# A change to a kernel

A Trainium2 kernel in raw Bass. Each change is traced through the code before it is run; then its result is given, and at the end why.

## The inputs

From the reference program:

~~~python
D_MODEL = 1024
BATCH = 1
SEQ = 256
DEPTH = 1
MOBA_HEAD_DIM = 64
MOBA_HEADS = (D_MODEL // 2) // MOBA_HEAD_DIM
MOBA_WIDTH = MOBA_HEADS * MOBA_HEAD_DIM
MOBA_BLOCK = 256
MOBA_TOPK = 3
Q_BLOCK = 128
GLA_HEADS = 4
GLA_VAL_DIM = (D_MODEL // 2) // GLA_HEADS
GLA_KEY_DIM = GLA_VAL_DIM // 2
GLA_VWIDTH = GLA_HEADS * GLA_VAL_DIM
GLA_KWIDTH = GLA_HEADS * GLA_KEY_DIM
GLA_GATE_RANK = 16
GLA_GATE_TAU = 16.0
GLA_CHUNK = 64
MIX_WIDTH = MOBA_WIDTH + GLA_VWIDTH
IN_COLS = 3 * MOBA_WIDTH + 2 * GLA_KWIDTH + 2 * GLA_VWIDTH + GLA_GATE_RANK
D_FF = 256 * ((8 * D_MODEL // 3 + 255) // 256)
CONV_WIDTH = 3
ROPE_THETA = 10000.0
EPS = 1e-6
MIX_WIDTH_2 = 256
CONV_K = 3
GMLP_GROUPS = 4
GMLP_CHUNK = 128
HEAD_DIM = 64
SB_HEADS = MIX_WIDTH_2 // HEAD_DIM
FOX_HEADS = MIX_WIDTH_2 // HEAD_DIM
N_BRANCH = 4
FFN_HIDDEN = -(-8 * D_MODEL // (3 * 256)) * 256
N_IN = sum(IN_SPLIT_SIZES)
_drawn_inputs = setup_inputs
def setup_inputs(seed=0):
    out = dict(first_inputs(seed))
    for name, value in second_inputs(seed + 1).items():
        if name != "x":
            out[name + "_2"] = value
    return out
def setup_inputs(seed=0):
    import zlib
    import numpy as np
    out = dict(_drawn_inputs(seed))
    spreads = {}
    factors = {'gla_norm_g': 4.744,
     'ffn_norm_g': 3.013,
     'conv_b': 3.082,
     'gmlp_ln_g_2': 5.066,
     'gmlp_ln_b_2': 22.05,
     'fox_q_norm_g_2': 7.994,
     'fox_k_norm_g_2': 8.0,
     'b_spatial_2': 2.783,
     'norm_ffn_g_2': 2.798}
    for name, (base, spread) in spreads.items():
        noise = np.random.default_rng([zlib.crc32(name.encode()), seed]).standard_normal(out[name].shape)
        drawn = base * np.exp(spread * noise) if base else spread * noise
        out[name] = __import__('jax').numpy.asarray(drawn.astype(out[name].dtype))
    for name, factor in factors.items():
        out[name] = (out[name] * factor).astype(out[name].dtype)
    return out
~~~

## The kernel

This version passes the check below. Parts that the changes do not touch are left out, as marked.

~~~python
from contextlib import ExitStack
import numpy as np
import concourse.bass as bass
from concourse import mybir
ALU = mybir.AluOpType
ACT = mybir.ActivationFunctionType
F32 = mybir.dt.float32
F32R = mybir.dt.float32r
AX_X = mybir.AxisListType.X
P = 128
T = 256
TT = T // P
D = 1024
# ... lines 14 to 32 left out
OUT1_BANKS = (0, 1, 3, 4)
SPLIT = 3
IN1 = ["gq", "gk", "mq0", "mk0", "mq1", "mk1", "mv0", "mv1", "gv0", "gv1", "gr0", "gr1"]
# ... lines 36 to 41 stand in the diff
             + [f"{x}{f}" for f in (FF - 2, FF - 1) for x in "gv"] + [f"d{f}" for f in range(FF - 3, FF)])
WARM = 8
TILED = {1: [("ffn1", "g0")], 3: [("ffn2", "g0")]}
FFN_PAIRS = (FF - 3) // 2 - 1
MERGE = [x for m in range(4) for x in ([f"l2_{m}", f"l3_{m}", f"m{m}"] + ([f"o{m - 1}"] if m else []))] + ["o3"]
STREAM = ([("in1", n) for n in IN1] + [("out1", n) for n in OUT1] + [("ffn1", n) for n in FFN_ORDER]
          + [("in2", n) for n in IN2] + [("in2", n) for n in EARLY]
          + [("mix2", n) for n in MERGE] + [("ffn2", n) for n in FFN_ORDER])
NS = len(STREAM)
AT = {key: i for i, key in enumerate(STREAM)}
GLA_LEVELS = [0, 128, 64, 32, 16, 8, 4, 2, 1]
LEVEL_SLAB = {n: max(2, i + 1) for i, n in enumerate(GLA_LEVELS)}
# ... lines 54 to 77 left out
SM_W = 128
def build(nc, x_in, slabs_in, vec_in, cst_in, out):
    with ExitStack() as ctx:
# ... lines 81 to 95 left out
        smh = sb("smh", [P, KT, SM_W], F32R)
# ... lines 97 to 102 left out
        arena = sb("arena", [P, arena_w])
# ... lines 104 to 118 left out
        def V(name):
            a, b = V_LAY[name]
            return vec[:, a:b]
# ... lines 122 to 134 left out
        S = {}
        def s(name):
            if name not in S:
                S[name] = sem(name)
            return S[name]
# ... lines 140 to 165 left out
        def tenant(name, bank, gives_back=1):
            filled, freed = sum(n > 0 for n in tenants[bank]), sum(tenants[bank])
            tenants[bank].append(gives_back)
            lease[name] = (bank, filled + 1, freed, gives_back)
        def bank(name):
            return ps[:, lease[name][0], :]
        def full(name):
            return bank_full[lease[name][0]], lease[name][1]
        def fills(name):
            return bank_full[lease[name][0]], 1
        def frees(name):
            return bank_free[lease[name][0]], 1
        def given_back(name):
            b, _, before, gives_back = lease[name]
            return bank_free[b], before + gives_back
# ... lines 181 to 208 left out
        for q in range(6):
            tenant(f"n1_{q}", (2, 5, 6, 7, 3, 4)[q], 2 if q < 4 else 4)
        for tt in range(TT):
            tenant(f"rows1_0_{tt}", tt)
        FREE = {"ffn1": 1, "ffn2": 1}
        ffn_lease = {}
        def ffn_tenants(k):
            for q in range(4):
                tenant(f"{k}_acc{q}", q, 0)
            ffn_lease[k] = [(sum(n > 0 for n in tenants[4 + b]), sum(tenants[4 + b])) for b in range(4)]
            for f in range(FF):
                for j in range(2):
                    tenants[4 + 2 * j].append(FREE[k])
# ... lines 222 to 230 stand in the diff
            tenant(f"sr{hh}", 5)
        tenant("so", 4)
        tenant("fqs", 2)
        tenant("fks", 3)
        for hh in range(FOX_H):
            tenant(f"fs{hh}", 2 + hh % 2)
            tenant(f"ft{hh}", 5)
        tenant("fo", 7)
        for i, n in enumerate(EARLY):
            for c in range(2):
                tenant(f"{n}_{c}", (1, 4, 0)[(2 * i + c) % 3])
        tenant("gm", 6)
# ... lines 243 to 278 left out
        proj_used = {"out1": sem("proj_used1"), "mix2": sem("proj_used2")}
        def consumed(n, i=None):
            stage, name = STREAM[n]
            for norm, slabs in TILED.items():
                if (stage, name) in slabs:
                    return full(f"rows{norm}_{slabs.index((stage, name))}_1")
            for started, (first, _) in enumerate(VALUE_PAIRS):
                if (stage, name) == ("in1", first):
                    return s("pair_started"), started + 1
            if stage in FREE:
                f = int(name[1:])
                if name[0] == "d":
                    return down_used[stage], f + 1 if i is None else f + 1 + 2 * i
                return hidden_full(stage, f, "gv".index(name[0]), i)
            if stage == "out1":
                return proj_used[stage], OUT1.index(name) + 1
            if stage == "mix2" and name[0] == "o":
# ... lines 296 to 302 stand in the diff
            return full(name)
        def piece(at, *shape):
            n = int(np.prod(shape))
            assert at + n <= arena_w, (at, shape)
            v = arena[:, at:at + n]
            if len(shape) == 1:
                return v
            names = "abcd"[:len(shape)]
            return v.rearrange(f"p ({' '.join(names)}) -> p {' '.join(names)}", **dict(zip(names, shape)))
# ... lines 312 to 343 left out
        cc, xc, yv = (piece(4096 + 512 * j, 2, T) for j in range(3))
        cbT = piece(7168, 2, T)
        zs, ea, Lt = ([piece(at + 384 * j, 384) for j in range(2)] for at in (0, 768, 1536))
        wt = [piece(at, 384) for at in (2304, 2688, 8704, 14592)]
        fsq = [piece(3072 + 512 * j, 2, T) for j in range(2)]
# ... lines 349 to 354 stand in the diff
        uT, vt = piece(11264, 2, T), piece(11776, TT, 256)
        vn = piece(12288, TT, 256)
        frs = [piece(12800, 2, T), piece(13312, 2, T)]
# ... lines 358 to 363 left out
        mh_all, ml_all = (t[:, :, :].rearrange("p k c -> p (k c)")[:, 0:1024].rearrange("p (a b) -> p a b", a=4)
                          for t in (smh, sml))
# ... lines 366 to 369 left out
        def small_half(t, j):
            return t[:, :, :].rearrange("p k c -> p (k c)")[:, 512 * j:512 * j + 512]
# ... lines 372 to 383 left out
        def level_halves(t, i):
            L = GLA_LEVELS[1 + i]
# ... lines 386 to 438 left out
        def _(pool):
            me = Chain("pool_step")
            def inverse_roots(n, tt):
                total = stat(n, 8 * tt + (5 if n == 2 else 1))
                if tt == 0 and n != 2:
                    pool.wait_ge(s("squares_made"), squares_until(n, tt))
                    pool.tensor_scalar(stat(n, 2), stat(n, 0), EPS, None, ALU.add).then_inc(s("eps_added"), 1)
# ... lines 446 to 465 left out
            pool.memset(smh[:, :, :].bitcast(F32), 0.0).then_inc(s("small_zero"), 1)
# ... lines 467 to 470 left out
            for i, L in enumerate(GLA_LEVELS[1:]):
                if i == 0:
                    continue
                if i >= 2:
                    pool.wait_ge(*full(f"lev{GLA_LEVELS[i - 1]}_1"))
# ... lines 476 to 490 left out
            pool.tensor_tensor(gains, V("fg").rearrange("p (k c) -> p k c", k=KT),
                               ident.unsqueeze(1).broadcast_to([P, KT, P]), ALU.mult).then_inc(s("gains_spread"), 1)
            pool.wait_ge(s("gated"), 4)
            me.step(pool, pool.tensor_tensor(fg2, V("fg"), V("fg"), ALU.mult))
            pool.wait_ge(s("gated"), 5)
            pool.tensor_scalar(fg2, fg2, EPS, None, ALU.add).then_inc(s("gains_squared"), 1)
            for tt in range(TT):
                inverse_roots(2, tt)
            residual_roots()
            pool.wait_ge(*given_back("v"))
# ... lines 501 to 506 stand in the diff
            for tt in range(TT):
                inverse_roots(3, tt)
        @block.scalar
        def _(act):
            me = Chain("act_step")
            def rnd(n, i=None):
                act.wait_ge(raw_full[n % RAW], 16 * (n // RAW + 1) if i is None else 16 * (n // RAW + 1) + i * 32)
                if n >= SPLIT:
                    act.wait_ge(*consumed(n - SPLIT, i))
                if n == AT[("in2", "fv")]:
                    slot = forget_slot(hiw_slots, n)
                    act.activation(slot[:, :, 0:SLAB_W], raw[:, n % RAW, :].rearrange("p (k c) -> p k c", k=KT), ACT.Copy)
                    act.activation(slot[:, :, SLAB_W:], small_columns(GATE_RANK, 8), ACT.Copy).then_inc(hi_made, 1)
                    return
                act.activation(hiw[:, n % SPLIT, :], raw[:, n % RAW, :], ACT.Copy).then_inc(hi_made, 1)
# ... lines 522 to 533 left out
            def first_turned():
                for kt in range(0, KT, 2):
                    act.wait_ge(*full(f"n0_{kt // 2}"))
                    act.activation(xhi[:, kt, :], bank(f"n0_{kt // 2}")[:, kt % 2 * T:(kt % 2 + 1) * T], ACT.Copy,
                                   scale=V("ng0")[:, kt:kt + 1]).then_inc(s("xhi_made"), 1)
# ... lines 539 to 546 left out
            def tile_turned(n, tt):
                for kt in range(KT):
                    name, k = turned_at(n, tt, kt)
                    if k == 0:
                        act.wait_ge(*full(name))
                    act.activation(xhi[:, kt, tt * P:(tt + 1) * P], bank(name)[:, k * P:(k + 1) * P], ACT.Copy,
                                   scale=V(f"ng{n}")[:, kt:kt + 1]).then_inc(s("xhi_made"), 1)
            def rows_out(n, i, tt):
                name = f"rows{n}_{i}_{tt}"
                act.wait_ge(*full(name))
                act.activation(rows_of[n][i][:, tt, :], bank(name)[:, 0:256], ACT.Copy).then_inc(*frees(name))
            def evacuate(name, dst, func=ACT.Copy, scale=1.0):
                act.wait_ge(*full(name))
                src = bank(name)
                if len(dst.shape) == 3:
                    src = src.rearrange("p (a b) -> p a b", a=dst.shape[1])
                return act.activation(dst, src, func, scale=scale).then_inc(*frees(name))
# ... lines 564 to 569 left out
            act.activation(row_half(hiw[:, 0, :], 0), row_half(raw[:, 0, :], 0), ACT.Copy).then_inc(s("half_hi"), 1)
            act.wait_ge(raw_full[0], 16)
            act.activation(row_half(hiw[:, 0, :], 1), row_half(raw[:, 0, :], 1), ACT.Copy).then_inc(hi_made, 1)
# ... lines 573 to 576 left out
            act.wait_ge(*full("z"))
            for c in range(2):
                act.activation(zb[:, c, :], bank("z")[:, c * T:(c + 1) * T], ACT.Identity,
                               bias=V("bgate")[:, c:c + 1]).then_inc(*frees("z"))
# ... lines 581 to 588 left out
            def diag01():
                for par in range(2):
                    act.wait_ge(*full(f"lev128_{par}"))
                    act.activation(Aoff[:, par], bank(f"lev128_{par}")[:, 0:256].rearrange(
                        "p (a b) -> p a b", a=2), ACT.Copy).then_inc(*frees(f"lev128_{par}"))
            def softmax_head(hh, pre, pex):
                act.wait_ge(s("max_made"), hh + 1)
                c = 48 + 8 * (hh % 2)
                if hh >= 2:
                    act.wait_ge(*full(turned_name(hh - 2)))
                act.activation(pex[hh % 2][:, 0:128], bank(f"{pre}{hh % 8}")[:, 0:128], ACT.Exp, scale=SCALE,
                               bias=st[:, c:c + 1], accum_out=st[:, c + 2:c + 3]).then_inc(s("exp_made"), 1)
                act.activation(pex[hh % 2][:, 128:384], bank(f"{pre}{hh % 8}")[:, 128:384], ACT.Exp, scale=SCALE,
                               bias=st[:, c + 1:c + 2], accum_out=st[:, c + 3:c + 4])\
                   .then_inc(*frees(f"{pre}{hh % 8}"))
            def turned_name(hh):
                return f"mt{hh}" if hh < 8 else f"ft{hh - 8}"
            def turned_probs(hh, pt):
                name = turned_name(hh)
                act.wait_ge(*full(name))
                if 4 <= hh < 8:
                    act.wait_ge(*pv_done(hh - 4))
                act.activation(pt[hh % 4], bank(name)[:, 0:384], ACT.Copy).then_inc(*frees(name))
            def head_out(name, chunk):
                act.wait_ge(*full(name))
                act.activation(yhi[:, chunk, :], bank(name)[:, 0:T], ACT.Copy).then_inc(s("head_hi"), 1)
            def four_heads_out(name, chunk):
                act.wait_ge(*full(name))
                act.activation(pair_of(yhi, chunk), bank(name), ACT.Copy).then_inc(s("head_hi"), 1)
            def gla_log(j):
                act.wait_ge(*full(f"gs{j}"))
                act.activation(orr[j], bank(f"gs{j}").rearrange("p (a b) -> p a b", a=2), ACT.Ln,
                               scale=1.0 / GLA_V, bias=eps).then_inc(*frees(f"gs{j}"))
# ... lines 622 to 624 left out
            def gla_hi(j):
                act.wait_ge(s("gy_made"), j + 1)
                act.activation(yhi[:, 4 + 2 * j:6 + 2 * j, :], orr[j], ACT.Copy).then_inc(s("gy_hi"), 1)
# ... lines 628 to 633 left out
            for k in range(2, 12):
# ... lines 635 to 645 left out
                if k == 10:
                    for j in range(2):
                        act.wait_ge(*full(f"go{j}"))
                        act.activation(osq[j], bank(f"go{j}").rearrange("p (a b) -> p a b", a=2),
                                       ACT.Square).then_inc(s("o_sq"), 1)
# ... lines 651 to 692 left out
            def ffn_step(k, f, i=None):
                splits = ffn_splits(k, f)
                par = f % 2
                for j in range(2):
                    for n in splits[j]:
                        rnd(n, i)
                    if i is None and f == 0 and j == 0:
                        act.wait_ge(*hidden_full(k, 0, 0))
                        act.activation((hid if k == "ffn1" else up)[0][0], ps[:, 4, :].rearrange("p (a b) -> p a b", a=2),
                                       ACT.Copy).then_inc(hidden_free(k, 0, 0)[0], 1)
# ... lines 703 to 727 left out
            def last_tap2s():
                act.wait_ge(*hidden_full("ffn1", FF - 1, 1))
                for c in range(2):
                    ch = NCH // 2 + 2 * (FF - 1) + c
                    act.activation(yb[0][:, 2 + c, :], last_hidden(c), ACT.Identity,
                                   scale=V("cw")[:, 2 * NCH + ch:2 * NCH + ch + 1],
                                   bias=V("cb")[:, ch:ch + 1]).then_inc(s("tap2"), 1)
            def silu_1(f, i=None):
                par = f % 2
                act.wait_ge(s("conv_made"), 4 * f + 2 if i is None else 4 * f + 2 + 8 * i)
                act.activation(sil[par], yb[par][:, 0:2, :].rearrange("p a b -> p (a b)"),
                               ACT.Silu).then_inc(s("silu_made"), 1)
            def y_high(k, f, i=None):
# ... lines 741 to 743 left out
                else:
                    act.wait_ge(s("gated" if k == "ffn1" else "gated2"), f + 1 if i is None else f + 1 + 2 * i)
                if f >= 2:
                    act.wait_ge(down_used[k], f - 1 if i is None else f - 1 + 2 * i)
                act.activation(yhi[:, 2 * par:2 * par + 2, :].rearrange("p a b -> p (a b)"), gt[par],
                               ACT.Copy).then_inc(s(f"g_hi_{k}"), 1)
# ... lines 750 to 789 left out
            def y_hi(k, chunk, src, wait):
                act.wait_ge(*wait)
                act.activation(yhi[:, chunk:chunk + 2, :], src, ACT.Copy).then_inc(s(f"y_hi{k}"), 1)
# ... lines 793 to 797 left out
                me.step(act, act.activation(ea[i % 2], ea[i % 2], ACT.Exp, scale=-1.0))
                act.activation(ea[i % 2], ea[i % 2], ACT.Ln, bias=1.0).then_inc(s("stick_ln"), 1)
            def stick_b(i):
# ... lines 801 to 810 stand in the diff
                    act.activation(frs[j], bank(n).rearrange("p (a b) -> p a b", a=2), ACT.Ln,
# ... lines 812 to 817 stand in the diff
                    act.wait_ge(*full(f"fv{tt}"))
                    act.activation(forget_rows[:, tt, :].rearrange("p (g c) -> p g c", g=4)[:, :, 0:2],
                                   bank(f"fv{tt}")[:, SLAB_W:FORGET_W].rearrange("p (g c) -> p g c", g=4), ACT.Copy)\
                       .then_inc(s("forget_columns"), 1)
                for tt in range(TT):
                    act.activation(fv[:, tt, :], bank(f"fv{tt}")[:, 0:SLAB_W], ACT.Copy).then_inc(*frees(f"fv{tt}"))
            def forget_biased():
                act.wait_ge(*full("f"))
                act.activation(fz, bank("f")[:, 0:T], ACT.Identity, bias=V("bf")).then_inc(*frees("f"))
            def forget_gates():
                act.wait_ge(*given_back("f"))
                me.step(act, act.activation(lsa, fz, ACT.Abs))
                me.step(act, act.activation(lse, lsa, ACT.Exp, scale=-1.0))
# ... lines 831 to 846 stand in the diff
                if k == 6:
                    forget_biased()
                if k == 7:
# ... lines 850 to 852 left out
                if k == 8:
                    act.wait_ge(*given_back("cx"))
                    for c in range(2):
                        act.activation(yv[:, c, :], xc[:, c, :], ACT.Copy,
                                       scale=V("wc2")[:, 4 + c:5 + c]).then_inc(s("yv_tap"), 1)
# ... lines 858 to 861 left out
                if 10 <= k <= 13:
                    softmax_head(8 + k - 10, "fs", pex2)
                if k == 15:
# ... lines 865 to 871 stand in the diff
                                       accum_out=st[:, 42 + tt:43 + tt]).then_inc(s("v_gelu"), 1)
            y_hi("b", 2, vt, (s("yb_made"), 1))
            base = AT[("mix2", "l2_0")]
# ... lines 875 to 881 left out
            for m in range(4):
# ... lines 883 to 893 left out
                if m >= 2:
                    act.wait_ge(proj_used["mix2"], m - 1)
                act.activation(merged(smh, m), macc[m % 2], ACT.Copy).then_inc(s("merged_hi"), 1)
# ... lines 897 to 908 left out
        def _(dve):
            me = Chain("dve_step")
            def res(n, i=None):
                dve.wait_ge(hi_made, n + 1 if i is None else n + 1 + 6 * i)
# ... lines 913 to 939 left out
            def first_turned():
                for kt in range(KT):
                    if kt % 2:
                        dve.wait_ge(s("odd_made"), kt // 2 + 1)
                    dve.scalar_tensor_tensor(
                        out=xlo[:, kt, :], in0=bank(f"n0_{kt // 2}")[:, kt % 2 * T:(kt % 2 + 1) * T],
                        scalar=V("ng0")[:, kt:kt + 1], in1=xhi[:, kt, :].bitcast(F32), op0=ALU.mult,
                        op1=ALU.subtract).then_inc(*frees(f"n0_{kt // 2}"))
            def quarter(n, q, used):
                dve.wait_ge(*(used if q == 3 else (s("quarter_out"), 3 * (n - 1) + q + 1)))
                dst = h[:, q // 2, q % 2 * 512:(q % 2 + 1) * 512]
                acc = OUT1_BANKS[q] if n == 1 else q
                dve.tensor_tensor(dst, ps[:, acc, :], dst, ALU.add).then_inc(s("h_made"), 1)
# ... lines 953 to 966 left out
            def weighted_sum(tt, nh):
# ... lines 968 to 972 left out
                dve.tensor_tensor_reduce(junk_two, squared[:, tt, nh, :], fg2[:, nh * 512:(nh + 1) * 512], 1.0,
                                         stat(2, 8 * tt + 4) if nh else EPS * EPS,
                                         ALU.mult, ALU.add, stat(2, 8 * tt + 4 + nh)).then_inc(s("half_summed"), 1)
# ... lines 976 to 983 left out
            def tile_turned(n, tt, kts):
                for kt in kts:
# ... lines 986 to 989 left out
                    dve.scalar_tensor_tensor(
                        out=xlo[:, kt, t_], in0=bank(name)[:, k * P:(k + 1) * P],
                        scalar=V(f"ng{n}")[:, kt:kt + 1], in1=xhi[:, kt, t_].bitcast(F32), op0=ALU.mult,
                        op1=ALU.subtract).then_inc(*frees(name))
# ... lines 994 to 1023 left out
            def two(name):
                return bank(name).rearrange("p (a b) -> p a b", a=2)
            def times_tokens(name, dst, scale=1.0):
                dve.wait_ge(*full(name))
                n = token_scale.unsqueeze(1).broadcast_to([P, 2, T])
                dve.scalar_tensor_tensor(out=dst, in0=two(name), scalar=scale, in1=n, op0=ALU.mult,
                                         op1=ALU.mult).then_inc(*frees(name))
# ... lines 1031 to 1034 left out
            dve.tensor_copy(smh[:, :, 0:GATE_RANK], gates).then_inc(s("small_hi"), 1)
# ... lines 1036 to 1050 left out
            dve.wait_ge(*full("tok"))
            dve.tensor_copy(token_scale, bank("tok")[:, 0:T]).then_inc(*frees("tok"))
            dve.wait_ge(*given_back("tok"))
            dve.wait_ge(*full("gg"))
            dve.tensor_tensor(ggT[0:GATE_RANK, :], bank("gg")[0:GATE_RANK, 0:T], token_scale[0:GATE_RANK, :],
                              ALU.mult).then_inc(*frees("gg"))
# ... lines 1057 to 1074 left out
            def level_scores(L):
                n = MASKED_LEVELS.index(L)
                m = C(C_LEV + 128 * n)
                for par in range(2):
                    dve.wait_ge(*full(f"lev{L}_{par}"))
                    src, dst = bank(f"lev{L}_{par}").rearrange("p (a b) -> p a b", a=4), Adiag[:, par]
                    if L == 0:
                        ins = dve.tensor_tensor(dst, src, m.unsqueeze(1).broadcast_to([P, 4, P]), ALU.mult)
                    else:
                        mask = m.bitcast(mybir.dt.int32)
                        dve.wait_ge(*given_back(f"lev{MASKED_LEVELS[n - 1]}_{par}"))
                        if L >= LATER_ALONE:
                            nb = P // (2 * L)
                            src, dst = (v.rearrange("p a (n l) -> p a n l", n=nb)[:, :, :, L:] for v in (src, dst))
# ... lines 1089 to 1128 left out
            def four_heads_low(name, chunk):
                head_outs[0] += 1
                dve.wait_ge(s("head_hi"), head_outs[0])
                dve.tensor_tensor(pair_of(ylo, chunk), bank(name), pair_of(yhi, chunk).bitcast(F32),
                                  ALU.subtract).then_inc(*frees(name))
# ... lines 1134 to 1200 left out
            def hidden_sum(k, f, j, i=None):
                par = f % 2
                if k == "ffn2" and f >= 2 and j == 0:
                    dve.wait_ge(s("silu_made2"), f - 1 if i is None else f - 1 + 2 * i)
                dve.wait_ge(*hidden_full(k, f, j, i))
                dve.tensor_reduce((hid if k == "ffn1" else up)[par][j], wide_hidden(j).rearrange("p c (a b) -> p c b a", a=2),
                                  AX_X, ALU.add).then_inc(hidden_free(k, f, j)[0], 1)
            def conv(f, j, i=None):
                par = f % 2
                dve.wait_ge(*hidden_free("ffn1", f, j, i))
                for c in range(2):
                    ch = j * (NCH // 2) + 2 * f + c
                    n = 4 * f + 2 * j + c + 1
                    dve.wait_ge(s("tap2"), n if i is None else n + 8 * i)
                    dst, src = yb[par][:, 2 * j + c, :], hid[par][j][:, c, :]
# ... lines 1216 to 1227 left out
            def last_conv():
                f = FF - 1
                for c in range(2):
                    ch = NCH // 2 + 2 * f + c
                    dve.wait_ge(s("tap2"), 4 * f + 2 + c + 1)
                    dst, src = yb[0][:, 2 + c, :], last_hidden(c)
# ... lines 1234 to 1242 left out
            def gate_1(f, i=None):
                par = f % 2
                made = (hidden_free("ffn1", f, 1)[0], 1) if f == FF - 1 else (s("gated"), 1)
                dve.wait_ge(s("silu_made"), f + 1 if i is None else f + 1 + 2 * i)
                dve.wait_ge(s("conv_made"), 4 * f + 4 if i is None else 4 * f + 4 + 8 * i)
                dve.tensor_tensor(gt[par], sil[par], yb[par][:, 2:4, :].rearrange("p a b -> p (a b)"),
                                  ALU.mult).then_inc(*made)
            def gate_2(f, i=None):
                par = f % 2
                dve.wait_ge(s("silu_made2"), f + 1 if i is None else f + 1 + 2 * i)
# ... lines 1253 to 1255 left out
            def y_low(k, f, i=None):
                par = f % 2
                dve.wait_ge(s(f"g_hi_{k}"), f + 1 if i is None else f + 1 + 2 * i)
# ... lines 1259 to 1296 left out
            def ffn(k):
# ... lines 1298 to 1305 left out
                if k == "ffn1":
                    dve.wait_ge(s("gains_spread"), 1)
                    me.step(dve, dve.tensor_reduce(gain, gains, AX_X, ALU.add))
                    dve.tensor_tensor(V("ng2"), V("ng2"), gain, ALU.mult).then_inc(s("gains_joined"), 1)
# ... lines 1310 to 1325 left out
            def stick_scores(i):
                dve.wait_ge(*full(f"ss{i}"))
# ... lines 1328 to 1332 left out
                dve.tensor_scalar(zs[i % 2][:, 128:256], z[:, 128:256], SCALE, None, ALU.mult).then_inc(*frees(f"ss{i}"))
            def stick_soft(i):
                dve.wait_ge(s("stick_ln"), i + 1)
                if i >= 2:
                    dve.wait_ge(*full(f"sr{i - 2}"))
                part, low_part = stick_parts[i % 2]
                dve.scalar_tensor_tensor(out=Lt[i % 2], in0=zs[i % 2], scalar=0.0, in1=ea[i % 2], op0=ALU.max, op1=ALU.add)
                dve.scalar_tensor_tensor(out=part, in0=zs[i % 2], scalar=0.0, in1=ea[i % 2], op0=ALU.max,
                                         op1=ALU.add).then_inc(s("stick_soft"), 1)
                dve.wait_ge(s("stick_soft"), i + 1)
                dve.tensor_tensor(low_part, Lt[i % 2], part.bitcast(F32), ALU.subtract).then_inc(s("stick_split"), 1)
            def stick_arg(i):
                dve.wait_ge(*full(f"sr{i}"))
                dve.tensor_tensor(zs[i % 2], zs[i % 2], bank(f"sr{i}")[:, 0:384], ALU.subtract)\
                   .then_inc(*frees(f"sr{i}"))
            def fox_square_low(j):
                dve.wait_ge(s("f_sq"), j + 1)
                dve.tensor_tensor(small_half(sml, j), fsq[j].rearrange("p a b -> p (a b)"),
                                  small_half(smh, j).bitcast(F32), ALU.subtract).then_inc(s("f_sq_low"), 1)
            def fox_normed(j):
                dve.wait_ge(s("f_rstd"), j + 1)
                dve.wait_ge(s("fox_filled"), 2)
# ... lines 1355 to 1362 stand in the diff
                me.step(dve, dve.scalar_tensor_tensor(out=lse, in0=fz, scalar=0.0, in1=lsa, op0=ALU.min,
                                                      op1=ALU.subtract))
                me.step(dve, dve.tensor_tensor_scan(lsa, onesT, lse, 0.0, ALU.mult, ALU.add))
                for par in range(2):
                    o = 64 * (1 - par)
                    for dst, at, scale in ((fqp, o, 1.0 / SCALE), (fkp, o + 32, -1.0 / SCALE)):
                        ins = dve.tensor_scalar(dst[at:at + 2, par::2, :],
# ... lines 1370 to 1390 left out
            def layer_norm():
# ... lines 1392 to 1396 left out
                dve.tensor_tensor(vn, vn, V("lnb").unsqueeze(1).broadcast_to([P, 2, 256]),
                                  ALU.add).then_inc(s("v_normed"), 1)
            def spatial_gate():
                dve.wait_ge(*full("gm"))
# ... lines 1401 to 1406 left out
                ins.then_inc(*frees("gm"))
                dve.wait_ge(*given_back("gm"))
                dve.tensor_tensor(vt, vt, uT, ALU.mult).then_inc(s("yb_made"), 1)
            def gate_sum(name, c, dst):
                dve.wait_ge(*full(f"{name}_{c}"))
                dve.tensor_reduce(dst, bank(f"{name}_{c}").rearrange("p (a b) -> p b a", a=2), AX_X, ALU.add)\
                   .then_inc(*frees(f"{name}_{c}"))
            dve.memset(onesT, 1.0)
            for k in range(19):
                if k >= 11:
                    n = EARLY[k - 11]
                    for c in range(2):
                        gate_sum(n, c, sg[:, int(n[1]), 2 * int(n[3]) + c, :])
                        if k == 17 and c == 0:
# ... lines 1421 to 1436 stand in the diff
                if 4 <= k <= 7:
                    stick_soft(k - 4)
                res(b2 + k + 3)
                if k in (5, 6):
                    fox_square_low(k - 5)
                if k == 8:
                    for j in range(2):
                        fox_normed(j)
# ... lines 1445 to 1462 left out
            for m in range(4):
# ... lines 1464 to 1468 left out
                for n in range(N_BRANCH):
# ... lines 1470 to 1477 left out
                    dve.wait_ge(*full(f"br{m}_{n}"))
                    dst = macc[m % 2] if n == 0 else mtmp[n % 2]
                    if m >= 2 and n == 0:
                        dve.wait_ge(s("merged_hi"), m - 1)
                    dve.tensor_tensor(dst, bank(f"br{m}_{n}"), gate, ALU.mult).then_inc(*frees(f"br{m}_{n}"))
# ... lines 1483 to 1492 left out
                dve.tensor_tensor(merged(sml, m), macc[m % 2],
                                  merged(smh, m).bitcast(F32), ALU.subtract).then_inc(s("merged_lo"), 1)
# ... lines 1495 to 1502 left out
            dve.tensor_tensor(base, ps[:, 3, :], base, ALU.add).then_inc(s("base_added"), 1)
# ... lines 1504 to 1506 left out
            for last in range(2):
                dve.wait_ge(*((down_used["ffn2"], FF) if last else (s("eighth_out"), 1)))
                dst = h[:, 1, D // 2 + last * D // 4:D // 2 + (last + 1) * D // 4]
                dve.tensor_tensor(dst, ps[:, 4 + last, 0:D // 4], dst, ALU.add).then_inc(s("h_made"), 1)
        @block.tensor
        def _(pe):
# ... lines 1513 to 1574 left out
            def feature_major(o, n, middle=None):
# ... lines 1576 to 1584 left out
            def feature_major_wide(banks, n, low_made, middle=None):
# ... lines 1586 to 1592 left out
                if middle is not None:
                    middle()
                for c in range(2):
                    cc_ = slice(c * P, (c + 1) * P)
# ... lines 1597 to 1603 stand in the diff
                for c in range(2):
                    take_bank(pe, f"{name}_{c}")
# ... lines 1606 to 1611 stand in the diff
                    for kt in range(KT):
                        mm = pe.matmul(o[:, 0:T], lo[:, kt, cc_], xhi[:, kt, :], start=False, stop=kt == KT - 1)
                    mm.then_inc(*fills(f"{name}_{c}"))
            def value_tile(name, tt, parts, last=True, kts=range(KT)):
# ... lines 1616 to 1620 left out
                for part in parts:
                    if part == "high":
                        pe.wait_ge(hi_made, n + 1)
                    elif part in ("both", "low"):
# ... lines 1625 to 1690 left out
            def turn_forget():
# ... lines 1692 to 1712 left out
            def project(stage, name, how, middle=None):
                n = AT[(stage, name)]
                take_bank(pe, name)
                pe.wait_ge(lo_made, n + 1)
                ins = how(bank(name), n) if middle is None else how(bank(name), n, middle)
                ins.then_inc(*fills(name))
# ... lines 1719 to 1936 left out
            def ffn_down(k, f, i=None, stops=()):
# ... lines 1938 to 1941 left out
                pe.wait_ge(s(f"g_lo_{k}"), f + 1 if i is None else f + 1 + 2 * i)
                pe.wait_ge(lo_made, n + 1 if i is None else n + 1 + 6 * i)
# ... lines 1944 to 1995 left out
                            mm.then_inc(down_used[k], 1)
            ffn("ffn1")
            def stick_scores(p):
# ... lines 1999 to 2005 stand in the diff
                    pe.matmul(o[:, T:T + P], skT[r, p, P:T], sqT[r, p, P:T], start=True, stop=True)\
                      .then_inc(*fills(f"ss{2 * p + i}"))
            def stick_sums(i):
# ... lines 2009 to 2011 left out
                for n, part in enumerate(stick_parts[i % 2]):
                    pe.matmul(bank(name)[:, 0:3 * P], exact(C_SUF), part, start=n == 0, stop=False)
                for n, part in enumerate(stick_parts[i % 2]):
                    mm = pe.matmul(bank(name)[:, P:2 * P], exact(C_ONE), part[:, 2 * P:3 * P], start=False, stop=n == 1)
                mm.then_inc(*fills(name))
            def stick_values():
                pe.wait_ge(s("stick_w"), 4)
                cols = [slice(i * HD, (i + 1) * HD) for i in range(4)]
                values(one_bank("so"), [(wt[i], sv[:, 0, cols[i]], sv[:, 1, cols[i]]) for i in range(4)]).then_inc(*fills("so"))
# ... lines 2021 to 2027 stand in the diff
                mm = pe.matmul(o[:, P:3 * P], fqp[:, i, P:T], fkp[:, i, :], start=True, stop=True)
                mm.then_inc(*fills(name))
# ... lines 2030 to 2035 left out
            def fox_norm(j):
                name = ("fqs", "fks")[j]
                take_bank(pe, name)
                pe.wait_ge(s("f_sq_low"), j + 1)
                pe.matmul(bank(name), exact(C_HEAD), small_half(smh, j), start=True, stop=False)
# ... lines 2041 to 2053 left out
            for k, name in enumerate(IN2 + EARLY):
                if k == 0:
                    take_bank(pe, "v")
                    value_tile("v", 0, ("both",), False)
                    take_bank(pe, "sv")
                    value_tile("sv", 0, ("high",), False)
                    value_tile("v", 0, ("second",))
                    value_tile("sv", 0, ("second",), False, range(0, KT // 2))
                    turn_tile(2, 1)
                    value_tile("sv", 0, ("second",), False, range(KT // 2, KT))
                    value_tile("v", 1, ("both",), False)
                    value_tile("sv", 0, ("low",))
# ... lines 2066 to 2077 stand in the diff
                if k in (4, 6):
                    stick_scores((k - 4) // 2)
                if k == 9:
                    pe.wait_ge(*given_back("sv"))
# ... lines 2082 to 2094 left out
            def mix_out(m):
# ... lines 2096 to 2101 left out
                out_slab(n, (2 * (m % 2), 2 * (m % 2) + 1), mh_all, ml_all, [bank(f"w2_{q}") for q in range(4)],
                         m == 0, False)\
                    .then_inc(proj_used["mix2"], 1)
            def mix_out_last_two():
# ... lines 2106 to 2118 left out
                part(2, 3, (1,)).then_inc(proj_used["mix2"], 1)
                part(3, 3).then_inc(proj_used["mix2"], 1)
# ... lines 2121 to 2251 left out
~~~

## The check

Each version is built for the chip and then run in the instruction-level simulator with its race detector on. The run must end, and the outputs must be finite and agree with the reference within bounds. A version can fail by a data race, a semaphore race, a deadlock, NaN or inf, wrong values, a read of memory that it has not written, or a refusal by the build. The simulator fills memory that was never written with NaN and refuses most reads of bytes that still belong to an earlier tile.

## Change 1, to the kernel above

~~~diff
--- before.py
+++ after.py
@@ -36,6 +36,8 @@
 VALUE_PAIRS = [("mv0", "mv1"), ("gv0", "gv1")]
 ROPED = ["mq0", "mk0", "mq1", "mk1"]
 IN2 = ["v", "sv", "sq", "sk", "fq", "fk", "fv", "cc", "cx", "cb", "u"]
+WIDE2 = ["sq", "sk", "fq", "fk"]
+POOLED = ["cc", "cb", "u"]
 OUT1 = ["o0", "o2", "o3", "o1"]
 EARLY = [f"e{n}_{m}" for n in range(2) for m in range(4)]
 FFN_ORDER = (["g0", "v0"] + [n for f in range(1, FF - 2) for n in (f"g{f}", f"v{f}", f"d{f - 1}")]
@@ -222,9 +224,10 @@
         ffn_tenants("ffn1")
         for q in range(6):
             tenant(f"n2_{q}", (4, 5, 6, 7, 2, 3)[q], 2 if q < 4 else 4)
-        for n, b in (("v", 0), ("sv", 1), ("sq", 2), ("sk", 3), ("fq", 6), ("fk", 7), ("fv0", 0), ("fv1", 4), ("cc", 1), ("cx", 0),
-                     ("cb", 1), ("u", 0)):
-            tenant(n, b, 2 if n in ("fq", "fk") else 1)
+        for n, b in (("v", 0), ("sv", 1), ("sq_0", 2), ("sq_1", 3), ("sk_0", 6), ("sk_1", 7), ("fq_0", 0), ("fq_1", 1),
+                     ("fk_0", 6), ("fk_1", 7), ("fv0", 0), ("fv1", 4), ("cc_0", 6), ("cc_1", 7), ("cx", 0),
+                     ("cb_0", 1), ("cb_1", 7), ("u_0", 0), ("u_1", 6)):
+            tenant(n, b)
         tenant("f", 4)
         for hh in range(4):
             tenant(f"ss{hh}", 2 + hh % 2)
@@ -296,7 +299,7 @@
                 return proj_used[stage], int(name[1:]) + 1
             if stage == "mix2" and name[0] == "m":
                 return full(f"br{name[1:]}_3")
-            if name in EARLY or stage == "mix2":
+            if name in EARLY + WIDE2 + POOLED or stage == "mix2":
                 return full(f"{name}_1")
             if name == "fv":
                 return full("fv1")
@@ -349,6 +352,8 @@
         sgl = [piece(4096 + 1024 * j, 2, 512) for j in range(2)]
         sqT, skT = piece(7168, 2, T), piece(7680, 2, T)
         sv = piece(8192, TT, 256)
+        both_parts = piece(3072, 2, 2, T)
+        wide_sums = dict(zip(WIDE2, (sqT, skT, piece(6656, 2, T), piece(12288, 2, T))))
         fqp, fkp = piece(5632, FOX_H, T), piece(9216, FOX_H, T)
         fv = piece(10240, TT, 256)
         fz = piece(10752, T)
@@ -501,6 +506,11 @@
             for j, dst in enumerate((fqp, fkp)):
                 pool.tensor_copy(dst, C(C_SEL + 4 * j, 4).unsqueeze(2).broadcast_to([P, FOX_H, T]))\
                     .then_inc(s("fox_filled"), 1)
+            for i, dst in enumerate((cc, cbT, uT)):
+                for c in range(2):
+                    pool.wait_ge(s("parts_out"), 2 * i + c + 1)
+                    pool.tensor_tensor(dst[:, c, :], both_parts[:, c, 0, :], both_parts[:, c, 1, :], ALU.add)\
+                        .then_inc(s("parts_added"), 1)
             pool.wait_ge(s("v_var"), 1)
             me.step(pool, pool.tensor_scalar(st[:, 46:48], st[:, 44:46], EPS, None, ALU.add))
             pool.tensor_tensor(st[:, 30:32], st[:, 46:48], mhalf, ALU.pow).then_inc(s("v_rstd"), 1)
@@ -801,10 +811,12 @@
                 act.wait_ge(*given_back(f"sr{i}"))
                 act.activation(wt[i], zs[i % 2], ACT.Exp).then_inc(s("stick_w"), 1)
             def fox_square(j):
-                act.wait_ge(*full(("fq", "fk")[j]))
-                src = bank(("fq", "fk")[j])
-                act.activation(fsq[j], src.rearrange("p (a b) -> p a b", a=2), ACT.Square)
-                act.activation(small_half(smh, j), src, ACT.Square).then_inc(s("f_sq"), 1)
+                name = ("fq", "fk")[j]
+                for c in range(2):
+                    act.wait_ge(*given_back(f"{name}_{c}"))
+                act.activation(fsq[j], wide_sums[name], ACT.Square)
+                act.activation(small_half(smh, j), wide_sums[name].rearrange("p a b -> p (a b)"), ACT.Square)\
+                   .then_inc(s("f_sq"), 1)
             def fox_norms():
                 for j, n in enumerate(("fqs", "fks")):
                     act.wait_ge(*full(n))
@@ -812,6 +824,16 @@
                                    scale=1.0 / HD, bias=eps).then_inc(*frees(n))
                     act.wait_ge(*given_back(n))
                     act.activation(frs[j], frs[j], ACT.Exp, scale=-0.5).then_inc(s("f_rstd"), 1)
+            def parts_out(name):
+                i = POOLED.index(name)
+                for c in range(2):
+                    act.wait_ge(*full(f"{name}_{c}"))
+                    if i:
+                        act.wait_ge(s("parts_added"), 2 * (i - 1) + c + 1)
+                    act.activation(both_parts[:, c].rearrange("p a b -> p (a b)"), bank(f"{name}_{c}"), ACT.Copy)\
+                       .then_inc(*frees(f"{name}_{c}"))
+                    act.wait_ge(*given_back(f"{name}_{c}"))
+                    act.sem_inc(s("parts_out"), 1)
             def forget_values_out():
                 act.wait_ge(s("rows_zero"), 1)
                 for tt in range(TT):
@@ -831,16 +853,18 @@
                 act.activation(lsa, lse, ACT.Ln, bias=1.0).then_inc(s("f_ln"), 1)
             tables("natural_log_exp_and_others")
             for k in range(19):
-                if k < 11 and IN2[k] in ("sq", "sk", "sv", "cc", "cb", "u", "v"):
-                    evacuate(IN2[k], {"sq": sqT, "sk": skT, "sv": sv, "cc": cc, "cb": cbT, "u": uT, "v": vt}[IN2[k]])
+                if k < 2:
+                    evacuate(IN2[k], {"sv": sv, "v": vt}[IN2[k]])
+                if k < 11 and IN2[k] in POOLED:
+                    parts_out(IN2[k])
                 if k == 6:
                     forget_values_out()
-                if k in (4, 5):
-                    fox_square(k - 4)
                 if 4 <= k <= 7:
                     stick_a(k - 4)
                 if 5 <= k <= 8:
                     stick_b(k - 5)
+                if k in (4, 5):
+                    fox_square(k - 4)
                 rnd(b2 + k + 3)
                 if k == 8:
                     fox_norms()
@@ -865,7 +889,7 @@
                     four_heads_out("fo", 6)
                 if k == 15:
                     act.wait_ge(*given_back("v"))
-                    act.wait_ge(*given_back("u"))
+                    act.wait_ge(s("parts_added"), 6)
                     act.activation(uT, uT, ACT.Gelu_apprx_tanh)
                     for tt in range(TT):
                         act.activation(vt[:, tt, :], vt[:, tt, :], ACT.Gelu_apprx_tanh,
@@ -1355,8 +1379,8 @@
                 name, dst = ("fq", "fk")[j], (fqp, fkp)[j]
                 for par in range(2):
                     r = slice(64 * par, 64 * par + 64)
-                    dve.scalar_tensor_tensor(out=dst[r, par::2, :], in0=two(name)[r], scalar=V(name + "g")[r],
-                                             in1=frs[j][r], op0=ALU.mult, op1=ALU.mult).then_inc(*frees(name))
+                    dve.scalar_tensor_tensor(out=dst[r, par::2, :], in0=wide_sums[name][r], scalar=V(name + "g")[r],
+                                             in1=frs[j][r], op0=ALU.mult, op1=ALU.mult).then_inc(s("fox_normed"), 1)
             def forget_sums():
                 dve.wait_ge(s("f_ln"), 1)
                 dve.wait_ge(s("fox_filled"), 2)
@@ -1421,16 +1445,19 @@
                             layer_norm()
                 if 4 <= k <= 7:
                     stick_scores(k - 4)
+                if k < 11 and IN2[k] in WIDE2:
+                    for c in range(2):
+                        gate_sum(IN2[k], c, wide_sums[IN2[k]][:, c, :])
                 if 5 <= k <= 8:
                     stick_arg(k - 5)
                 if k == 8:
-                    dve.wait_ge(*given_back("cc"))
+                    dve.wait_ge(s("parts_added"), 2)
                     dve.wait_ge(*full("cx"))
                     dve.tensor_tensor(xc, two("cx"), cc, ALU.mult).then_inc(*frees("cx"))
                     forget_sums()
                 if k == 14:
                     conv_taps()
-                    dve.wait_ge(*given_back("cb"))
+                    dve.wait_ge(s("parts_added"), 4)
                     dve.tensor_tensor(yv, cbT, yv, ALU.mult).then_inc(s("ya_made"), 1)
                 if 10 <= k <= 13:
                     masked_max(8 + k - 10, f"fs{k - 10}")
@@ -1597,7 +1624,7 @@
                     for kt in range(KT):
                         mm = pe.matmul(banks[:, c, 0:T], lo[:, kt, cc_], xhi[:, kt, :], start=False, stop=kt == KT - 1)
                 return mm
-            def gate_slab(stage, name):
+            def gate_slab(stage, name, middle=None):
                 n = AT[(stage, name)]
                 hi, lo = slab_views(n, KT)
                 pe.wait_ge(hi_made, n + 1)
@@ -1606,6 +1633,8 @@
                     o, cc_ = bank(f"{name}_{c}"), slice(c * P, (c + 1) * P)
                     for kt in range(KT):
                         pe.matmul(o, hi[:, kt, cc_], xx[:, kt].rearrange("p a b -> p (a b)"), start=kt == 0, stop=False)
+                    if c == 0 and middle is not None:
+                        middle()
                 pe.wait_ge(lo_made, n + 1)
                 for c in range(2):
                     o, cc_ = bank(f"{name}_{c}"), slice(c * P, (c + 1) * P)
@@ -1999,7 +2028,8 @@
                 pair = [(bank(f"ss{i}"), slice(64 * (i % 2), 64 * (i % 2) + 64)) for i in (2 * p, 2 * p + 1)]
                 for i in (2 * p, 2 * p + 1):
                     take_bank(pe, f"ss{i}")
-                pe.wait_ge(*given_back("sk"))
+                for c in range(2):
+                    pe.wait_ge(*given_back(f"sk_{c}"))
                 for o, r in pair:
                     pe.matmul(o[:, 0:T], skT[r, p, 0:P], sqT[r, p, :], start=True, stop=True)
                 for i, (o, r) in enumerate(pair):
@@ -2021,7 +2051,7 @@
             def fox_scores(i):
                 name = f"fs{i}"
                 take_bank(pe, name)
-                pe.wait_ge(*given_back("fk"))
+                pe.wait_ge(s("fox_normed"), 4)
                 pe.wait_ge(s("forget_made"), 1)
                 o = bank(name)
                 pe.matmul(o[:, 0:P], fqp[:, i, 0:P], fkp[:, i, 0:P], start=True, stop=True)
@@ -2066,12 +2096,12 @@
                     value_tile("v", 1, ("second",)).then_inc(*fills("v"))
                 elif k == 1:
                     value_tile("sv", 1, ("both", "second")).then_inc(*fills("sv"))
-                elif name in EARLY:
-                    gate_slab("in2", name)
+                elif name in EARLY + WIDE2 + POOLED:
+                    gate_slab("in2", name, turn_forget if name == "cc" else None)
                 elif name == "fv":
                     forget_values()
                 else:
-                    project("in2", name, feature_major, turn_forget if name == "cc" else None)
+                    project("in2", name, feature_major)
                 if k == 8:
                     for j in range(2):
                         fox_norm(j)
~~~

### Trace

1. The hunks in order.
 - New lists WIDE2 (sq, sk, fq, fk) and POOLED (cc, cb, u).
 - Bank tenants: these seven slabs become `_0`/`_1` pairs, one free each; cx stays in bank 0.
 - `consumed`: these names return `full(f"{name}_1")`.
 - Arena: `both_parts` at 3072, and `wide_sums` in sqT, skT, 6656 and 12288.
 - Pool: six adds into cc, cbT, uT; semaphores `parts_out` and `parts_added`.
 - ScalarE: `fox_square` reads `wide_sums` and moves after stick_a/stick_b; new `parts_out`; changed loop and gelu wait.
 - VectorE: `fox_normed` reads `wide_sums` and increments `fox_normed`; `gate_sum` runs for WIDE2; two waits become `parts_added`.
 - TensorE: `gate_slab` gains `middle`, and the waits on sk and fk change.

2. Do the bank orders agree with the issue order?
 - Bank 0: v, fq_0, fv0, cx, u_0. Bank 1: sv, fq_1, cb_0.
 - Bank 6: sk_0, fk_0, cc_0, u_1, later gm. Bank 7: sk_1, fk_1, cc_1, cb_1, later fo.
 - Slab order is sq(2), sk(3), fq(4), fk(5), fv(6), cc(7), cx(8), cb(9), u(10), so each bank's list follows TensorE's order.
 - `gate_sum` increments frees once per half, `parts_out` once per half, and `tenant(n, b)` counts one. The counts agree.

3. Can the waits form a cycle?
 - At k=4 TensorE runs fq, then stick_scores(0), which needs `sk_0`/`sk_1` given back by VectorE at k=3.
 - VectorE at k=4 takes ss0, then sums fq. ScalarE runs stick_a(0), then fox_square(0), which waits for those sums.
 - At k=5 VectorE sums fk before `stick_arg(0)`. ScalarE's stick_b(0) precedes fox_square(1), so that order also closes.
 - At k=6 ScalarE's `forget_biased()` needs "f" from turn_forget. That runs as `middle` of cc after half 0's high matmuls, which need `hi_made` b2+8, reached by ScalarE's rnd at k=4.
 - No cycle appears in the printed lines. The body of turn_forget is left out.

4. Do the pool counts meet?
 - `parts_out("cc")` raises the count to 1 and 2; cb takes it to 3 and 4; u to 5 and 6. Pool waits `2 * i + c + 1`, that is 1 to 6.
 - For cb, half 0, ScalarE waits `parts_added` 1 before overwriting; for u, half 1, it waits 4. The pool's read of each half is done by then.
 - The `act.sem_inc` follows a wait on the copy's own free increment. The Trainium skill says engine-attached updates fire on instruction completion, so the copy has landed before the pool is told.
 - Pool operands are all SBUF, as they must be.

5. Arena ranges.
 - fqp spans 5632 to 6656, so wide_sums["fq"] at 6656 to 7168 abuts it and sqT starts at 7168.
 - wide_sums["fk"] shares 12288 to 12800 with vn, written by the late layer_norm.
 - That later write is on VectorE, and fox_norms and later waits have drained ScalarE's fox_square(1) read by then.
 - cbT shares 7168 with sqT. The pool's cb add follows the cb slab on TensorE, which follows both stick_scores. The skill states matmuls complete in program order, so those reads are over.

6. both_parts shares with `fsq = [piece(3072 + 512 * j, 2, T) for j in range(2)]`.
 - `both_parts = piece(3072, 2, 2, T)` has 1024 words: half c=0 covers 3072 to 3584, exactly fsq[0]; half c=1 covers 3584 to 4096, exactly fsq[1].
 - fsq[j] is written by ScalarE's fox_square(j) at k=4 and 5, and read by VectorE's `fox_square_low(j)` at k=5 and 6.
 - Question: is each read finished before ScalarE's cc copy at k=7?

7. Half 0.
 - fox_square_low(0) sits at the end of VectorE's k=5.
 - ScalarE at k=6 runs stick_b(1), which waits `given_back("sr1")`, incremented by stick_arg(1) at VectorE k=6, later in its strict FIFO. This closes.

8. Half 1.
 - VectorE at k=6 issues stick_scores(2), stick_arg(1), stick_soft(2), res(b2+9), and only then fox_square_low(1), whose increment is `f_sq_low`=2.
 - ScalarE must learn of that, or of something later on VectorE, before `act.activation(both_parts[:, 1]...)`.
 - ScalarE at k=6 waits: fv0/fv1, stick_a(2) on the scores, stick_b(1) on sr1, rnd(b2+9) on fv1, and full("f"). None lies after fox_square_low(1).
 - ScalarE at k=7 begins with parts_out("cc"), ahead of stick_a(3) and rnd. It waits only on full(cc_0), its own free, and full(cc_1); `if i:` skips the parts_added wait for cc.

9. Can full(cc_1) carry the order through TensorE?
 - cc needs `lo_made` b2+8, which is res(b2+7) at VectorE k=4; fk_0 and fk_1 freed at VectorE k=5; and the middle.
 - Before it, stick_scores(1) needs ss0 and ss1 freed, VectorE k=4 and 5.
 - stick_sums placements are left out, but the most they can wait for is stick_soft(2) or stick_arg(1), both ahead of fox_square_low(1).
 - `fox_norm`, the reader of `f_sq_low`, runs at k == 8, after cc. "f" in bank 4 is freed from fv1 by ScalarE, not VectorE.

10. Before the change ScalarE evacuated cc straight into 4096, so that evacuation wrote nothing on fsq. Now the write of 3584 to 4096 by ScalarE and the read of the same words by VectorE's fox_square_low(1) have no ordering path in the printed code.

11. Remaining places.
 - fox_scores waits `fox_normed` 4, and two calls with two halves give 4.
 - The gelu waits `parts_added` 6, the last u add.
 - xc reads cc after `parts_added` 2. These close.

12. The forecast is a data race on fsq[1] against both_parts half 1. The remaining doubt is whether the omitted turn_forget holds a wait on late VectorE work; no printed line suggests one.

Verdict before the run: it fails with a data race (chance of passing: 23 in 100).

### Result

The version failed with a data race.

~~~text
RaceCondition: Single-core race (core 0)
WRITE(arena) without proper synchronization with prior op READ(arena) which is DVE instruction #416, but this WRITE is only synchronized with DVE instructions through #411.
Prior Instruction I-2139 : DVE TensorTensor wait:S[f_sq]>=2 out=[dt.float32r@sml_set+512:[[1024, 128], [1, 512]]] in=[dt.float32@arena_set+3584:[[15104, 128], [1, 512]], dt.float32@smh_set+512:[[1024, 128], [1, 512]]] op=AluOpType.subtract  update:S[f_sq_low]++1
Current Instruction I-881 : ACT Activation wait:S[bank_full7]>=8 out=[dt.float32@arena_set+3584:[[15104, 128], [1, 512]]] in=[dt.float32@ps_set+3584:[[4096, 128], [1, 512]], 0, 1, 0] func=ActivationFunctionType.Copy  update:S[bank_free7]++1
~~~

## Trying a fix

Step 10 found this fault. DVE instruction #416 is `fox_square_low(1)`, reading 512 words at arena 3584. ScalarE's copy of `cc_1` (`bank_full7` >= 8) writes those words, ordered only after DVE #411. The repair must make that copy wait for `f_sq_low` 2; `parts_out` is where the reuse starts.

~~~diff
--- before.py
+++ after.py
@@ -831,4 +831,6 @@
                     if i:
                         act.wait_ge(s("parts_added"), 2 * (i - 1) + c + 1)
+                    else:
+                        act.wait_ge(s("f_sq_low"), c + 1)
                     act.activation(both_parts[:, c].rearrange("p a b -> p (a b)"), bank(f"{name}_{c}"), ACT.Copy)\
                        .then_inc(*frees(f"{name}_{c}"))
~~~

Each cc half now follows the read of its `fsq` half. No cycle shows: `fox_square_low(1)` needs `f_sq` 2 from ScalarE at k=5, and the VectorE work ahead of it needs ScalarE only through k=6, while the new wait stands at k=7. VectorE alone raises `f_sq_low`, in order, so counts 1 and 2 are safe. The main risk is a second fault hidden behind this one: left-out lines may place `pex2` or other late pieces over `both_parts`. Chance of passing: 77 in 100.

The patched version passed the check.

The run confirms that ordering the cc copies after the `fsq` reads removes the race and closes no cycle; the patched version was not run on a chip. The patch cures the fault. It gives up the overlap of the half 1 copy with `fox_square_low(1)` and with the VectorE work just ahead of it, which the copy did not wait for before: the message has the copy ordered only after #411, and the new wait orders it after #416. The half 0 wait was already met through `given_back("sr1")`, and no run tested it alone. That VectorE needs ScalarE only through k=6 rests partly on the left-out body of `res`.

## Why change 1 failed

The deciding rule is that a write must be ordered after another engine's earlier read of the same words. It comes from the message and from the Trainium skill's overview, which calls engines independent processors and unsynced concurrent access a real hazard. Before the change ScalarE evacuated cc into its own piece, so that evacuation wrote nothing on `fsq`. On a chip `fox_square_low(1)` could then read cc's parts, not yet summed, in place of the squares (not run).

The trace in hindsight. The forecast was right, for the right cause. Steps 8 and 9 decided it: no ScalarE wait before the cc copy lies after `fox_square_low(1)`, and `full("cc_1")` cannot carry that order.

Step 9 rested in part on the left-out `stick_sums` placements, and steps 3 and 12 on the unprinted `turn_forget`; the failure settles that none of these supplied the order. The patched version keeps the bank plan, the `fox_square` move and the pool adds, so the cycle doubts of step 3 are settled for that version. Step 7's clearing of half 0 agrees with the message, which blames only half 1.

To carry over. When a new staging buffer is laid over an arena region, find the last read of each old piece by another engine and the wait that orders the first new write after it. Check the first trip separately when a guard such as `if i:` skips its wait.
